# A change to a kernel

A Trainium2 kernel in Tile. Each change is traced through the code before it is run; then its result is given, and at the end why.

## The inputs

From the reference program:

~~~python
D_MODEL = 2048
BATCH = 1
SEQ = 512
DEPTH = 1
CHUNK = 64
MEM_TOKENS = 256
NORM_EPS = 1e-6
GDN_HEAD_DIM = 128
GDN_WIDTH = D_MODEL // 2
GDN_HEADS = GDN_WIDTH // GDN_HEAD_DIM
GDN_CONV = 4
GDN_COLS = 4 * GDN_WIDTH + 2 * GDN_HEADS
RWKV_HEAD_DIM = 64
RWKV_WIDTH = D_MODEL - GDN_WIDTH
RWKV_HEADS = RWKV_WIDTH // RWKV_HEAD_DIM
RWKV_DECAY_RANK = 64
RWKV_AAA_RANK = 64
RWKV_GATE_RANK = 160
RWKV_GN_EPS = 64e-5
RWKV_COLS = 3 * RWKV_WIDTH + RWKV_DECAY_RANK + RWKV_AAA_RANK + RWKV_GATE_RANK
IN_PROJ_COLS = GDN_COLS + RWKV_COLS
XA_HEADS = 4
XA_HEAD_DIM = D_MODEL // XA_HEADS
D_FF = 4 * D_MODEL
kernel_name = "hybrid_gdn_rwkv7_xattn_block"
~~~

The reference program's inputs, by name, type and shape:

~~~text
x: float32 [1, 512, 2048]
mem: float32 [1, 256, 2048]
norm_mix: float32 [1, 2048]
w_in: float32 [1, 2048, 7472]
gdn_conv_w: float32 [1, 4, 3072]
gdn_A_log: float32 [1, 8]
gdn_dt_bias: float32 [1, 8]
gdn_norm_w: float32 [1, 128]
rwkv_mu: float32 [1, 3360]
rwkv_w0: float32 [1, 1024]
rwkv_w2: float32 [1, 64, 1024]
rwkv_a0: float32 [1, 1024]
rwkv_a2: float32 [1, 64, 1024]
rwkv_g2: float32 [1, 160, 1024]
rwkv_k_k: float32 [1, 1024]
rwkv_k_a: float32 [1, 1024]
rwkv_r_k: float32 [1, 16, 64]
rwkv_ln_w: float32 [1, 1024]
rwkv_ln_b: float32 [1, 1024]
w_out: float32 [1, 2048, 2048]
norm_xattn: float32 [1, 2048]
norm_mem: float32 [1, 2048]
xattn_wq: float32 [1, 2048, 2048]
xattn_wk: float32 [1, 2048, 2048]
xattn_wv: float32 [1, 2048, 2048]
xattn_wo: float32 [1, 2048, 2048]
norm_mlp: float32 [1, 2048]
mlp_w_up: float32 [1, 2048, 8192]
mlp_w_down: float32 [1, 8192, 2048]
norm_final: float32 [2048]
~~~

## The kernel

This version passes the check below. Parts that the changes do not touch are left out, as marked.

~~~python
import math
from contextlib import ExitStack
import numpy as np
import concourse.bass as bass
import concourse.tile as tile
from concourse import mybir
F32 = mybir.dt.float32
F32R = mybir.dt.float32r
AF = mybir.ActivationFunctionType
ALU = mybir.AluOpType
AX = mybir.AxisListType
PSUM = bass.MemoryType.PSUM
DRAM = bass.MemoryType.DRAM
P = 128
T = 512
M = 256
KD = 16
GH = 8
NIN = 59
C = math.exp(-0.5)
CST = {}
_off = 0
for _n, _w in (("ident", 128), ("ones", 128), ("mA", 128),
               ("lv64", 2 * 64), ("cen", 64), ("sneg", 128), ("mbias", 128),
               ("rst64", 512)):
    CST[_n] = (_off, _w)
    _off += _w
NCST = _off
PRM = {}
_off = 0
for _n, _w in (("norm_mix", 16), ("norm_xattn", 16), ("norm_mem", 16), ("norm_mlp", 16),
               ("norm_final", 16), ("mu", 27), ("w0", 8), ("a0", 8), ("kk", 8), ("ka", 8),
               ("rk", 8), ("lnw", 8), ("lnb", 8), ("conv", 96), ("gnw", 1), ("dtb", 1),
# ... lines 34 to 37 left out
def constants():
    c = np.zeros((P, NCST), np.float32)
    def put(name, a):
        o, w = CST[name]
        c[:, o:o + w] = a
    i = np.arange(P)
    put("ident", np.eye(P))
    put("ones", 1.0)
    j = np.arange(64)
    st = (j[:, None] < j[None, :]).astype(np.float32)
    inc = (j[:, None] <= j[None, :]).astype(np.float32)
    put("mA", np.tile(np.concatenate([st, inc], 1), (2, 1)))
    def level(n, s):
        a = np.arange(n)
        blk = a[:, None] // (2 * s) == a[None, :] // (2 * s)
        return (blk & (a[:, None] % (2 * s) >= s) & (a[None, :] % (2 * s) < s)).astype(np.float32)
    put("lv64", np.concatenate([np.tile(level(64, 16 << l), (2, 1)) for l in range(2)], 1))
    put("cen", np.tile(np.eye(64) - 1.0 / 64, (2, 1)))
    put("sneg", -(i[:, None] < i[None, :]).astype(np.float32))
# ... lines 57 to 62 stand in the diff
    es = ExitStack()
    pc = es.enter_context(tc.tile_pool(name="pc", bufs=1))
    pd = es.enter_context(tc.tile_pool(name="pd", bufs=1, space=DRAM))
    ps = es.enter_context(tc.tile_pool(name="ps", bufs=1, space=PSUM))
    pw = es.enter_context(tc.tile_pool(name="pw", bufs=1))
    pa = es.enter_context(tc.tile_pool(name="pa", bufs=1))
    pq_cm = tc.tile_pool(name="pq", bufs=1)
    pq = pq_cm.__enter__()
    prm = pc.tile([P, NPRM], F32, name="prm")
    nc.sync.dma_start(prm, I["prm"])
    NC0 = 256
    cst0 = pc.tile([P, NC0], F32, name="cst0")
    cst = pq.tile([P, NCST - NC0], F32, name="cst")
    def K(name):
        o, w = CST[name]
        return cst0[:, o:o + w] if o < NC0 else cst[:, o - NC0:o - NC0 + w]
    def col(name, i=0):
        o, w = PRM[name]
        return prm[:, o + i:o + i + 1]
    def cols(name):
        o, w = PRM[name]
        return prm[:, o:o + w]
    ident, ones = K("ident"), K("ones")
    def cbias(v, nm):
        t = pc.tile([P, 1], F32, name=f"cb_{nm}")
        V.memset(t, float(v))
        return t
    b_eps6 = cbias(1e-6, "e6")
    b_gn = cbias(64e-5, "gn")
    b_one = cbias(1.0, "one")
    b_lq = cbias(-0.5 * math.log(128.0), "lq")
    def psb(nm, tag="mx", bufs=2):
        return tile_of(ps, [P, 512], F32, tag, nm, bufs)
    def mm(o, l, r, start=True, stop=True):
        PE.matmul(o, l, r, start=start, stop=stop)
    def rsq(o, x, scale, eps):
        S.activation(o, x, AF.Ln, bias=eps, scale=scale)
        S.activation(o, o, AF.Exp, scale=-0.5)
    def split(src, hi, lo, gain=None):
        if gain is None:
            S.copy(hi, src)
            V.tensor_tensor(out=lo, in0=src, in1=hi.bitcast(F32), op=ALU.subtract)
        else:
            S.activation(hi, src, AF.Copy, scale=gain)
            V.scalar_tensor_tensor(out=lo, in0=src, scalar=gain, in1=hi.bitcast(F32),
# ... lines 108 to 110 left out
    def wraw():
        wcnt[0] += 1
        return tile_of(pw, [P, 1024], F32, "wraw", f"wraw{wcnt[0]}", NWR)
    def wsplit():
        scnt[0] += 1
        return (tile_of(pw, [P, 1024], F32R, "whi", f"whi_{scnt[0]}", NWS),
                tile_of(pw, [P, 1024], F32R, "wlo", f"wlo_{scnt[0]}", NWS))
    def wload(src):
        raw = wraw()
        nc.sync.dma_start(raw if len(src.shape) == 2 else raw.rearrange("p (a b) -> p a b", b=P), src)
# ... lines 121 to 123 left out
    def gemm(pt, wsrc, nk, hi, lo):
        for h in range(nk // 8):
            wh, wl = wload(wsrc[:, h * 1024:(h + 1) * 1024] if nk > 8 else wsrc)
            for kk in range(8):
                k = h * 8 + kk
                sl = slice(kk * P, (kk + 1) * P)
# ... lines 130 to 132 left out
    clock = dict.fromkeys(("PE", "DVE", "ACT", "POOL", "SP"), 0.0)
    landed, seen, slot, holder, turns = {}, {}, {}, {}, {}
    state = {"table": "", "dma": 0.0, "shape": None}
    CROSS = 150.0
    def tile_of(pool, shape, dt, tag, nm, bufs):
        t = pool.tile(shape, dt, tag=tag, name=nm, bufs=bufs)
        turns[tag] = turns.get(tag, -1) + 1
        slot[t.tensor.name] = (tag, turns[tag] % bufs)
        holder[tag, turns[tag] % bufs] = t.tensor.name
        return t
# ... lines 143 to 147 left out
    class Lane:
        def __init__(self, eng, key, wait=0.0, margin=0.0):
            self.eng, self.key, self.slack = eng, key, (wait, margin)
        def __getattr__(self, nm):
            def op(*a, **k):
                aps = [x for x in list(a) + [k[n] for n in sorted(k) if n != "out"] if isinstance(x, bass.AP)]
                out = k["out"] if "out" in k else aps.pop(0)
                return self.key, nm, getattr(self.eng, nm), a, k, out, aps, self.slack
            return op
    SL, SM = Lane(nc.sync, "SP", wait=6000.0), Lane(nc.sync, "SP", margin=2500.0)
    DV, AC, GS, TE, SY = (Lane(e, k) for e, k in ((V, "DVE"), (S, "ACT"), (GP, "POOL"), (PE, "PE"), (nc.sync, "SP")))
    def cost(op):
        eng, nm, _, a, k, out, ins, _ = op
        n = out.free_size()
        if eng == "PE":
            l = ins[0]
            if l.dtype == F32R:
                return n * 0.417 + (13.3 if state["shape"] is None else 120.0)
            sh = (l.partition_size(), l.free_size())
            sw = 0 if state["shape"] == sh or sh == (128, 128) else 100
            if nm == "transpose":
                return sw + (110 if sh[0] > 64 else 40)
            if sh == (64, 64):
                return sw + (32 if op[5].tensor.name[:2] in ("ri", "gi", "pa", "pv", "pu", "pw", "pk") else 59)
            return sw + (115 if sh[0] < 128 and n == 128 else 2 * max(n * 0.84, 114))
        if eng == "DVE":
            if nm == "memset":
                return 60 + 0.3 * n
            if nm == "tensor_scalar":
                return 210 + 0.45 * n
            if nm == "tensor_tensor_scan":
                return 90 + 2.2 * n
            return 190 + 1.05 * n if nm == "scalar_tensor_tensor" else 154 + 1.05 * n
        if eng == "ACT":
            need = {AF.Tanh: "e", AF.Ln: "l", AF.Exp: "e"}.get(a[2] if len(a) > 2 else None)
            return (140 + 0.885 * n + 80 * sum(isinstance(x, bass.AP) for x in k.values())
                    + (40 if len(a) > 2 else 0) + (1283 if need and need != state["table"] else 0))
        if eng == "POOL":
            return 116 + 0.75 * n if nm == "memset" else 235 + 2.3 * n
        return 100.0
    def start(op):
        eng, out = op[0], where(op[5])
        t = clock[eng]
        for b, log in [(where(i), landed) for i in op[6]] + [(out, landed), (out, seen)]:
            x, by = log.get(b, (0.0, eng))
            if eng == "SP" and by == "DMA" and b == out and log is landed:
                continue
            t = max(t, x + op[7][0] + (0.0 if by == eng else CROSS))
        return t
    def issue(op):
# ... lines 198 to 203 stand in the diff
            size = math.prod(out.shape) * 4
            state["dma"] = max(state["dma"], t + 330) + size / 300
            t, eng = max(state["dma"] + 700, t + 2900) + slack[1], "DMA"
        else:
            t += d
            clock[eng] = t
        if eng == "PE":
            state["shape"] = None if ins[0].dtype == F32R else (ins[0].partition_size(), ins[0].free_size())
        if eng == "ACT" and len(a) > 2 and a[2] in (AF.Tanh, AF.Ln, AF.Exp):
            state["table"] = "l" if a[2] == AF.Ln else "e"
        landed[where(out)] = (t, eng)
        for i in ins:
            b = where(i)
            if seen.get(b, (0.0, 0))[0] < t:
                seen[b] = (t, eng)
    events = set()
    chains = []
    def chain(gen, rank, done=None):
        chains.append([gen, rank, done, None, None])
    def after(*ev):
        return lambda: ev in events
    def run():
        while chains:
            best = None
            for c in list(chains):
                while c[3] is None:
                    if c[4] is not None:
# ... lines 231 to 235 left out
                    except StopIteration:
                        chains.remove(c)
                        if c[2] is not None:
                            events.add(c[2])
# ... lines 240 to 244 left out
                if c[3] is None:
# ... lines 246 to 248 left out
                if best is None or key < best[0]:
# ... lines 250 to 257 left out
        yield AC.activation(o, x, AF.Ln, bias=eps, scale=scale)
# ... lines 259 to 262 left out
    def split_(src, hi, lo, gain=None):
        if gain is None:
            yield AC.copy(hi, src)
            yield DV.tensor_tensor(out=lo, in0=src, in1=hi.bitcast(F32), op=ALU.subtract)
        else:
            yield AC.activation(hi, src, AF.Copy, scale=gain)
            yield DV.scalar_tensor_tensor(out=lo, in0=src, scalar=gain, in1=hi.bitcast(F32),
                                          op0=ALU.mult, op1=ALU.subtract)
    lock = []
# ... lines 272 to 274 left out
        hi, lo = (tile_of(pm, [P, 512], F32R, t, f"{t}_{pt.tensor.name}", 1) for t in ("sumh", "suml"))
        yield from split_(sq, hi, lo)
        yield TE.matmul(pt, which, lo, start=True, stop=False)
        yield TE.matmul(pt, which, hi, start=False, stop=True)
        lock.pop()
    def act_tile(nm, dt=F32R):
# ... lines 281 to 285 left out
    pm_cm = tc.tile_pool(name="pm", bufs=1)
    pm = pm_cm.__enter__()
    cnt = [0]
    def tl(tag, w=512, bufs=1, shape=None):
        cnt[0] += 1
        return tile_of(pm, shape or [P, w], F32, tag, f"{tag}_{cnt[0]}", bufs)
# ... lines 292 to 311 left out
    def rawload(i):
# ... lines 313 to 315 left out
        o = raws[i] if len(wq[i][1].shape) == 2 else raws[i].rearrange("p (a b) -> p a b", b=M)
        return SY.dma_start(o, wq[i][1])
    def loader():
        w = nm = 0
        for i, (kind, _) in enumerate(wq):
            yield lambda: i in raws
            if kind == "w":
                if w in (2, 3):
                    hi, lo = (tile_of(pm, [P, 1024], F32R, t, f"w{t}", 1) for t in ("BK", "AR", "GA", "GB")[2 * w - 4:2 * w - 2])
# ... lines 325 to 329 left out
                if w in piece:
                    yield after("piece", w)
                    yield from split_(raws[i][:, 512:], hi[:, 512:], lo[:, 512:])
                else:
                    yield from split_(raws[i], hi, lo)
# ... lines 335 to 337 left out
            else:
                yield from (memory if kind == "m" else squares)(nm % 4, raws[i])
                nm += 1
# ... lines 341 to 344 left out
    def consts():
        yield lambda: len(xr) == KD
        yield SY.dma_start(cst0, I["cst"][:, 0:NC0])
        yield SY.dma_start(cst, I["cst"][:, NC0:])
        events.add(("consts",))
    def late(i):
        yield lambda: len(xr) == KD and i - 1 in raws
        yield rawload(i)
    def pieces():
        for i in piece:
            halves[i] = hi, lo = wsplit()
            yield from split_(piece[i], hi[:, 0:512], lo[:, 0:512])
            events.add(("piece", i))
    def half(i):
        return lambda: i in halves and (i not in piece or ("piece", i) in events)
    xhi, xlo = [], []
    acc = tl("r")
    xr = {}
    XA = 8
    def xload(k):
        xr[k] = tl(("gq", "gk", "gv", "gz", "gkn", "gqn", "gEs", "gEG", "gqd", "gAq", "gkt", "tA", "E2", "k", "kp", "Kt")[k])
        return SY.dma_start(xr[k], I["xT"][:, k, :])
    def xin():
        for k in range(KD):
            hi, lo = act_tile(f"xhi{k}"), act_tile(f"xlo{k}")
            yield from split_(xr[k], hi, lo, col("norm_mix", k))
            xhi.append(hi)
            xlo.append(lo)
            if k + XA < KD:
                yield xload(k + XA)
    def xsum():
        yield AC.activation(rstd[:, 0:1], b_one, AF.Ln)
        for k in range(KD):
            yield lambda: len(xhi) > k
            if k == 0:
                yield AC.activation(acc, xr[k], AF.Square)
            else:
                sq = short()
                yield AC.activation(sq, xr[k], AF.Square)
                yield DV.tensor_tensor(out=acc, in0=acc, in1=sq, op=ALU.add)
        yield after("consts")
        pt = psb("pss", "scr", 1)
        yield TE.matmul(pt, ones, acc, start=True, stop=True)
        yield from rsq_(rstd, pt, 1.0 / 2048, b_eps6)
    dp = pq.tile([P, 28], F32, name="dp")
    omu, nA = dp[:, 0:27], dp[:, 27:28]
    hw0, ha0, hka, hgnw, hconv = (cols(n) for n in ("w0", "a0", "ka", "gnw", "conv"))
    onesr = pq.tile([P, P], F32R, name="onesr")
    bonesr = pq.tile([P, P], F32R, name="bonesr")
    def derived():
        yield DV.tensor_scalar(out=omu, in0=cols("mu"), scalar1=-1.0, scalar2=1.0, op0=ALU.mult, op1=ALU.add)
        for t in (hw0, ha0, hka, hgnw, hconv):
            yield DV.tensor_scalar(out=t, in0=t, scalar1=0.5, scalar2=None, op0=ALU.mult)
        yield after("consts")
        yield DV.tensor_copy(onesr, ones)
        yield DV.memset(bonesr.bitcast(F32), 0.0)
        for h in (slice(0, 64), slice(64, 128)):
            yield DV.tensor_copy(bonesr[h, h], ones[h, h])
    ybuf = [pm.tile([P, 515], F32, name=f"y{i}") for i in range(NY)]
    yfree = list(range(NY))
    ys = {}
    def evict(n, pt):
        yield after("rstd")
        yield lambda: bool(yfree)
        b = yfree.pop(0)
        yield DV.tensor_tensor(out=ybuf[b][:, 3:515], in0=pt, in1=rstd, op=ALU.mult)
        ys[n] = b
        events.add(("py", n))
# ... lines 413 to 433 left out
    def projections():
# ... lines 435 to 453 left out
        for i, (n, h) in enumerate(kpo):
# ... lines 455 to 470 left out
            khl.append(t)
            chain(kevict(n, pt, t[:, 0:M], t[:, M:2 * M]), 0)
        for i in range(2 * KD):
            n, g = i // 2, i % 2
            yield after("kp", KD - 2 + i) if i < 2 else after("kq", i - 2)
# ... lines 476 to 478 left out
            for hh, pt in enumerate(pts):
                for d in range(4):
                    k = g * 8 + hh * 4 + d
                    sl = slice((hh * 4 + d) * P, (hh * 4 + d + 1) * P)
                    ab = [TE.matmul(pt, wh[:, sl], khl[k], start=d == 0, stop=d == 3),
                          TE.matmul(pt[:, 0:M], wl[:, sl], khl[k][:, 0:M], start=False, stop=False)]
# ... lines 485 to 487 left out
    def kevict(n, pt, hi, lo):
        if n == 0:
            yield after("mrs")
        else:
            yield after("kp", n - 1)
        u, t, mw = rstd[:, M:2 * M], ybuf[macc[0]][:, 0:M], ybuf[macc[0]][:, M:2 * M]
        yield AC.copy(u, pt[:, M:2 * M])
        yield DV.tensor_tensor(out=t, in0=pt[:, 0:M], in1=u, op=ALU.add)
        yield DV.tensor_tensor(out=t, in0=t, in1=mw, op=ALU.mult)
        yield from split_(t, hi, lo)
        events.add(("kp", n))
        if n == KD - 1:
            yield after("mrs", 1)
            yfree.append(macc[0])
    def qevict(i, pts):
        yield lambda: bool(yfree)
        b = yfree.pop(0)
        for hh, pt in enumerate(pts):
            o = ybuf[b][:, hh * M:(hh + 1) * M]
            yield AC.copy(o, pt[:, 0:M])
            yield DV.tensor_tensor(out=o, in0=o, in1=pt[:, M:2 * M], op=ALU.add)
        events.add(("kq", i))
        yield SY.dma_start(KQd[i // 2][:, i % 2 * 512:i % 2 * 512 + 512], ybuf[b][:, 0:512])
        yfree.append(b)
    def shiftmix(n, mi, o):
        yield after("py", n)
        y = ybuf[ys[n]]
        yield AC.activation(o, y[:, 2:514], AF.Copy, scale=col("mu", mi))
        yield DV.scalar_tensor_tensor(out=o, in0=y[:, 3:515], scalar=omu[:, mi:mi + 1],
                                      in1=o, op0=ALU.mult, op1=ALU.add)
        yfree.append(ys.pop(n))
    wa = pq.tile([P, T], F32, name="wa")
    sgh, sgl, sst = (pq.tile([P, T], F32R, name=n) for n in ("sgh", "sgl", "sst"))
    RT = pq.tile([P, 4, 3, 8], F32, name="RT")
    Rd = pd.tile([64, T], F32, name="Rd", tag="Rd")
    def rows():
        R = tl("gE")
        yield DV.memset(R, 0.0)
        rs128 = tl("bon")
        g8 = slice(32, 40)
        b8 = slice(64, 72)
        yield after("rstd")
        yield AC.activation(nA, col("alog"), AF.Exp)
        yield DV.tensor_scalar(out=nA, in0=nA, scalar1=-1.0, scalar2=None, op0=ALU.mult)
        yield DV.memset(rs128[g8, :], 1.0)
        for c in range(4):
            yield DV.memset(rs128[g8, c * P:c * P + 1], 0.0)
        yield after("derived")
        yield from shiftmix(0, 0, wa)
        yield AC.activation(wa[0:64, :], wa[0:64, :], AF.Tanh)
        sg1, y2 = tl("gAq"), tl("gkt")
        yield from shiftmix(1, 1, sg1)
        yield AC.activation(sg1, sg1, AF.Tanh, scale=0.5)
        yield DV.tensor_scalar(out=sg1, in0=sg1, scalar1=0.5, scalar2=0.5, op0=ALU.mult, op1=ALU.add)
        yield from split_(sg1, sgh, sgl)
        events.add(("lowrank",))
        yield from shiftmix(2, 2, y2)
        yield AC.activation(y2[0:32, :], y2[0:32, :], AF.Tanh, scale=0.5)
        yield AC.activation(R[b8, :], y2[b8, :], AF.Tanh, scale=0.5)
        yield DV.tensor_scalar(out=y2[0:32, :], in0=y2[0:32, :], scalar1=0.5, scalar2=0.5,
                               op0=ALU.mult, op1=ALU.add)
        yield AC.copy(sst[0:32, :], y2[0:32, :])
        yield AC.copy(sst[64:96, :], y2[0:32, :])
        yield DV.tensor_tensor(out=y2[0:32, :], in0=y2[0:32, :], in1=sst[0:32, :].bitcast(F32), op=ALU.subtract)
        yield AC.copy(sst[32:64, :], y2[0:32, :])
        x_, e_ = short(t="st"), tl("gkn")
        yield DV.tensor_scalar(out=x_[g8, :], in0=y2[g8, :], scalar1=col("dtb")[g8, :], scalar2=None, op0=ALU.add)
        yield DV.scalar_tensor_tensor(out=e_[g8, :], in0=x_[g8, :], scalar=-1.0, in1=x_[g8, :],
                                      op0=ALU.mult, op1=ALU.min)
        yield AC.activation(e_[g8, :], e_[g8, :], AF.Exp)
        yield AC.activation(e_[g8, :], e_[g8, :], AF.Ln, bias=b_one[g8, :])
        yield DV.scalar_tensor_tensor(out=x_[g8, :], in0=x_[g8, :], scalar=0.0, in1=e_[g8, :],
                                      op0=ALU.max, op1=ALU.add)
        yield DV.tensor_scalar(out=x_[g8, :], in0=x_[g8, :], scalar1=nA[g8, :], scalar2=None, op0=ALU.mult)
        yield DV.tensor_tensor_scan(out=R[g8, :], data0=rs128[g8, :], data1=x_[g8, :], initial=0.0,
                                    op0=ALU.mult, op1=ALU.add)
        R3 = R.rearrange("p (c t) -> p c t", t=P)
        tail = tl("gqn")
        t3 = tail.rearrange("p (c t) -> p c t", t=P)
        yield DV.tensor_tensor(out=t3[g8], in0=R3[g8, :, P - 1:P].broadcast_to([8, 4, P]),
                               in1=R3[g8], op=ALU.subtract)
        yield AC.activation(R[96:104, :], tail[g8, :], AF.Exp)
        yield DV.tensor_scalar(out=R[b8, :], in0=R[b8, :], scalar1=0.5, scalar2=0.5, op0=ALU.mult, op1=ALU.add)
        pt = psb("prt", "scg", 1)
        for c in range(4):
            yield TE.transpose(pt[:, c * P:(c + 1) * P], R[:, c * P:(c + 1) * P], ident)
        yield SY.dma_start(Rd, R[32:96, :])
        yield DV.tensor_copy(RT, pt.rearrange("p (c a b) -> p c a b", a=4, b=32)[:, :, 1:4, 0:8])
    hA, hB = HALF = slice(0, 64), slice(64, 128)
    solving = []
    TAU = [0] * 4 + [1] * 4
    def pairs(*lists):
        for i in range(0, max(map(len, lists)), 2):
            for l in lists:
                yield from l[i:i + 2]
    WTz = pq.tile([P, 7, P], F32, name="WTz")
    BTz = pq.tile([P, 7, P], F32, name="BTz")
    TtG = pq.tile([P, 4, P], F32, name="TtG")
# ... lines 586 to 604 left out
    def inverse_blocks(nm, store, m, tags, temps, ready, out, moved=False):
# ... lines 606 to 630 left out
        for t, dst in (("T", Tm), ("U", Tt)):
            full = views(bg[m, t])[0]
            n = m // 2
            for z in (0, 1):
                if t == "T" or not moved:
                    yield SM.dma_start(dst[HALF[z]], full[:, z * n:z * n + n, :])
                else:
                    for c in (0, n // 2):
                        yield SM.dma_start(dst[HALF[z ^ (c > 0)], c:c + n // 2, :],
                                           full[:, z * n + c:z * n + c + n // 2, :])
        out += [Tm, Tt]
    def inverse_levels(nm, Tm, Tt, N3, tags, big):
# ... lines 643 to 645 left out
        def prod(a, b, out, l, r):
            return TE.matmul(out[HALF[b]], l[HALF[a]], r[HALF[a]], start=True, stop=True)
        for l in range(2):
            mk = K("lv64")[:, l * 64:(l + 1) * 64].unsqueeze(1).broadcast_to([P, 2, 64])
            xt = tl(tags[0])
            X = v(xt)
            px = [psb(f"{nm}x{l}", "mg"), psb(f"{nm}w{l}", "mg")]
            pr = lambda c, r: prod(r, r ^ c // 2, col64(px[c // 2], c % 2), N3[:, c, r * 64:r * 64 + 64], Tm[:, c, :])
            yield from pairs([pr(*x) for x in L], [pr(*x) for x in H])
            for f in (0, 1):
                yield DV.tensor_tensor(out=X[:, f * 2:f * 2 + 2], in0=v(px[f])[:, 0:2], in1=mk, op=ALU.mult)
            A, B = psb(f"{nm}u{l}", "mg"), psb(f"{nm}t{l}", "mg")
            tx = lambda c, a, b, o, n: prod(a, b, col64(o, n), Tt[:, c, :], X[:, c, :])
            xt_ = lambda c, a, b, o, n: prod(a, b, col64(o, n), X[:, c, :], Tt[:, c, :])
            if l == 0:
                yield from pairs([tx(c, r, r, A, 4 + c) for c, r in L] + [xt_(c, r, r, A, c) for c, r in L + H],
# ... lines 662 to 665 left out
                for a, b, x in ((hA, hB, 64), (hB, hA, 0)):
                    yield AC.copy(big[b, 2:4, x:x + 64], Tt[a, 2:4])
        yield from pairs([p for c in (0, 1) for p in (tx(c, 0, 0, A, c), xt_(c, 1, 1, A, c))],
                         [p for c in (2, 3) for p in (tx(c, 1, 0, B, c - 2), xt_(c, 0, 1, B, c - 2))])
        for f, pt in ((0, A), (2, B)):
            yield DV.tensor_tensor(out=Tm[hA, f:f + 2], in0=Tm[hA, f:f + 2], in1=v(pt)[hA, 0:2], op=ALU.add)
        for f, pt, x in ((0, A, Tt[hB, 0:2]), (2, B, big[hB, 2:4, 64:128])):
            yield DV.tensor_tensor(out=big[hB, f:f + 2, 64:128], in0=x, in1=v(pt)[hB, 0:2], op=ALU.add)
        ys_ = [prod(0, 1, col64(B, 4 + c), N3[:, c, 64:128], Tm[:, c, :]) for c in range(4)]
        us = [xt_(c, c // 2, 0, (A, B)[c // 2], 2 + c % 2) for c in (0, 2, 1, 3)]
        for p in zip(us, ys_):
            yield from p
        Y = xt[:, 256:512]
        yield DV.tensor_copy(Y[hB], B[hB, 256:512])
        for f, pt, x in ((0, A, Tt[hA, 0:2]), (2, B, big[hA, 2:4, 0:64])):
            yield DV.tensor_tensor(out=big[hA, f:f + 2, 0:64], in0=x, in1=v(pt)[hA, 2:4], op=ALU.add)
        for c in range(4):
            yield TE.matmul(col64(A, 4 + c)[hA], Y[hB, c * 64:(c + 1) * 64], big[hB, c, 64:128], start=True, stop=True)
        yield DV.tensor_copy(big[hA, :, 64:128], v(A[:, 256:512])[hA])
    def rwkv(j):
        base = 3 + 7 * j
        js = slice(j * P, (j + 1) * P)
        lw = tl("lw", P)
        yield SM.dma_start(lw, I["w2a2"][:, js])
        c3 = lambda a: a.rearrange("p (c t) -> p c t", t=64)
        yield after("lowrank")
        yield after("zeros")
        pW, pA = psb(f"pW{j}"), psb(f"pA{j}")
        yield TE.matmul(pW, lw[0:64, :], wa[0:64, :], start=True, stop=True)
        yield TE.matmul(pA, lw[64:128, :], wa[64:128, :], start=True, stop=True)
        tw = short()
        yield AC.activation(tw, pW, AF.Tanh, scale=0.5, bias=hw0[:, j:j + 1])
        tA = tl("tA")
        yield AC.activation(tA, pA, AF.Tanh, scale=0.5, bias=ha0[:, j:j + 1])
        yield DV.tensor_scalar(out=tw, in0=tw, scalar1=-0.5 * C, scalar2=-0.5 * C, op0=ALU.mult, op1=ALU.add)
        Lg = short()
        yield DV.tensor_tensor_scan(out=Lg, data0=K("rst64"), data1=tw, initial=0.0, op0=ALU.mult, op1=ALU.add)
        E1 = tl("E1", shape=[P, 8, 65])
        yield DV.memset(E1[:, :, 0:1], 1.0)
        yield AC.activation(E1[:, :, 1:65], c3(Lg), AF.Exp)
        E2 = tl("E2")
        yield AC.activation(E2, Lg, AF.Exp, scale=-1.0)
        k_ = tl("k")
        yield from shiftmix(base + 1, 4 + 3 * j, k_)
        sq = short()
        yield AC.activation(sq, k_, AF.Square, scale=col("kk", j))
        pn = psb(f"pn{j}")
        yield from sums_(pn, bonesr, sq)
        kp = tl("kp")
        yield DV.tensor_scalar(out=kp, in0=tA, scalar1=-1.0, scalar2=hka[:, j:j + 1], op0=ALU.add, op1=ALU.mult)
        yield DV.scalar_tensor_tensor(out=kp, in0=kp, scalar=1.0, in1=k_, op0=ALU.add, op1=ALU.mult)
        yield from rsq_(sq, pn, 1.0, b_eps6)
        kk = short()
        yield DV.scalar_tensor_tensor(out=kk, in0=k_, scalar=col("kk", j), in1=sq, op0=ALU.mult, op1=ALU.mult)
        r_ = tl("r")
        yield from shiftmix(base, 3 + 3 * j, r_)
        v_ = tl("v")
        yield from shiftmix(base + 2, 5 + 3 * j, v_)
        if j:
            yield after("po", j - 1)
        lam = tl("lam", 8, 2)
        yield DV.tensor_copy(lam.unsqueeze(2), E1[:, :, 64:65])
        BK = tl("BK", shape=[P, 8, 2, 64])
        kE = short()
        yield DV.scalar_tensor_tensor(out=kE, in0=kk, scalar=0.5, in1=E2, op0=ALU.mult, op1=ALU.mult)
        AR = tl("AR", shape=[P, 8, 2, 64])
        yield DV.scalar_tensor_tensor(out=AR[:, :, 0, :], in0=c3(kk), scalar=-1.0, in1=E1[:, :, 0:64],
                                      op0=ALU.mult, op1=ALU.mult)
        yield DV.tensor_tensor(out=AR[:, :, 1, :], in0=c3(r_), in1=E1[:, :, 1:65], op=ALU.mult)
        for h, a, b in ((hA, 0, 1), (hB, 1, 0)):
            yield DV.scalar_tensor_tensor(out=BK[h, :, a, :], in0=c3(tA)[h], scalar=1.0, in1=c3(kE)[h],
                                          op0=ALU.add, op1=ALU.mult)
            yield DV.tensor_tensor(out=BK[h, :, b, :], in0=c3(kp)[h], in1=c3(E2)[h], op=ALU.mult)
        flat = lambda a: a.rearrange("p a b -> p (a b)")
        G = [tl(f"G{nm}", shape=[P, 8, P]) for nm in "AB"]
        GA, GB = G
        for q in range(2):
            pgs = [psb(f"pg{nm}{j}_{q}") for nm in "AB"]
            for c in range(4):
                for pg, h in zip(pgs[::-1], (hB, hA)):
                    yield TE.matmul(pg[:, c * P:(c + 1) * P], flat(BK[h, q * 4 + c]), flat(AR[h, q * 4 + c]),
                                    start=True, stop=True)
            for pg, g in zip(pgs, G):
                yield DV.tensor_tensor(out=g[:, q * 4:q * 4 + 4, :], in0=pg.rearrange("p (c t) -> p c t", t=P),
                                       in1=K("mA").unsqueeze(1).broadcast_to([P, 4, P]), op=ALU.mult)
        def store(full):
            yield SY.dma_start(full[:, 0:8, :], GA[hA, :, 0:64])
            yield SY.dma_start(full[:, 8:16, :], GB[hB, :, 0:64])
        inv = []
        chain(inverse_blocks(f"ri{j}", store, 16, ("k", "r", "E2"), lambda: (short(), short(240)), lambda: True, inv,
                             True), 1, ("ri", j))
        yield DV.scalar_tensor_tensor(out=kp, in0=r_, scalar=col("rk", j), in1=kp, op0=ALU.mult, op1=ALU.mult)
        pb = psb(f"pb{j}")
        yield from sums_(pb, bonesr, kp)
        if j:
            yield after("end", j - 1)
        bon = tl("bon")
        yield DV.tensor_tensor(out=bon, in0=pb, in1=v_, op=ALU.mult)
        events.add(("bon", j))
        CS = [slice(c * 64, (c + 1) * 64) for c in range(8)]
        L4, H4 = [(h, c) for c in range(4) for h in (0, 1)], [(h, c) for c in range(4, 8) for h in (0, 1)]
        def prod(a, b, out, l, r):
            return TE.matmul(out[HALF[b]], l[HALF[a]], r[HALF[a]], start=True, stop=True)
        Kt = tl("Kt")
        pks = [psb(f"pk{nm}_{j}") for nm in "AB"]
        for c in range(8):
            for h, pk in zip((hB, hA), pks[::-1]):
                yield TE.transpose(pk[:, CS[c]], flat(BK[h, c]), ident[h, h])
        for h, x, y, pk in ((hA, 0, hB, pks[0]), (hB, 64, hA, pks[1])):
# ... lines 775 to 778 left out
        pv = psb(f"pv{j}")
        pat = [psb(f"pat{j}"), psb(f"pau{j}", "scr", 1)]
        tr = lambda h, c: prod(h, h ^ TAU[c], pat[TAU[c]][:, CS[c % 4]], AR[:, c, 0, :], ident[:, HALF[h]])
        vs = [prod(h, 1 - h, pv[:, CS[c]], v_[:, CS[c]], K("cen")) for h, c in L4 + H4]
        yield from pairs([tr(*x) for x in L4], vs)
        yield from (tr(*x) for x in H4)
        UV = tl("BK", shape=[P, 2, 512])
        U, VV = UV[:, 0], UV[:, 1]
        yield AC.copy(VV, pv)
        At = tl("kp")
        for f in (0, 1):
            yield AC.copy(At[:, f * 256:f * 256 + 256], pat[f][:, 0:256])
        pak, pkv = [psb(f"pak{j}"), psb(f"pal{j}", "scr", 1)], psb(f"pkv{j}")
        kv = lambda h, c: prod(1 - h, 1 - h ^ (1 - TAU[c]), pak[1 - TAU[c]][:, CS[c % 4]], G[h][:, c, 0:64], VV[:, CS[c]])
        yield from pairs([kv(*x) for x in H4], [kv(*x) for x in L4] +
                         [prod(1 - h, h, pkv[:, CS[c]], Kt[:, CS[c]], VV[:, CS[c]]) for h, c in (L4 + H4)[:14]])
        AkV = tl("tA")
        for f in (0, 1):
            yield AC.copy(AkV[:, f * 256:f * 256 + 256], pak[1 - f][:, 0:256])
        Qs = tl("Qs")
        yield DV.tensor_tensor(out=c3(Qs)[:, 1:8], in0=c3(pkv)[:, 0:7],
                               in1=lam[:, 0:7].unsqueeze(2).broadcast_to([P, 7, 64]), op=ALU.mult)
# ... lines 801 to 804 left out
        yield after("ri", j)
        Tt = inv[1]
        Tm = inv[0]
        for l in range(2):
            X = c3(tl("k"))
            mk = K("lv64")[:, l * 64:(l + 1) * 64].unsqueeze(1).broadcast_to([P, 4, 64])
            px = [psb(f"ri{j}x{l}"), psb(f"ri{j}w{l}")]
            pr = lambda h, c: prod(h, h ^ TAU[c], px[TAU[c]][:, CS[c % 4]], G[h][:, c, 0:64], Tm[:, c, :])
            yield from pairs([pr(*x) for x in L4], [pr(*x) for x in H4])
            for f in (0, 1):
                yield DV.tensor_tensor(out=X[:, f * 4:f * 4 + 4], in0=c3(px[f])[:, 0:4], in1=mk, op=ALU.mult)
            p2 = psb(f"ri{j}u{l}")
            up = [prod(h ^ TAU[c], h ^ TAU[c], p2[:, CS[c]], X[:, c, :], Tt[:, c, :]) for h, c in L4 + H4]
            if l == 0:
                p1 = [psb(f"ri{j}s{l}", "scr", 1), psb(f"ri{j}t{l}")]
                pr = lambda h, c: prod(h ^ TAU[c], h, p1[TAU[c]][:, CS[c % 4]], Tt[:, c, :], X[:, c, :])
                yield from pairs([pr(*x) for x in L4] + up, [pr(*x) for x in H4])
                for f in (0, 1):
                    c = slice(f * 4, f * 4 + 4)
                    yield DV.tensor_tensor(out=Tm[:, c], in0=Tm[:, c], in1=c3(p1[f])[:, 0:4], op=ALU.add)
            else:
                pov = psb(f"pov{j}")
# ... lines 827 to 833 stand in the diff
        l, r = ([p for x in z for p in pr(*x)] for z in (L4, H4))
        yield from pairs(l[0::2] + l[5::2], r[0::2] + r[1::2])
        for h in (0, 1):
            for f in (0, 1):
                c = slice(f * 4 or 1, f * 4 + 4)
                yield AC.copy(WTz[HALF[h], c.start - 1:c.stop - 1, h * 64:h * 64 + 64],
                              c3(pq_[f])[HALF[h], c.start - f * 4 + 4:8])
        for f in (0, 1):
            yield DV.tensor_copy(U[:, f * 256:f * 256 + 256], pq_[f][:, 0:256])
        if j < 7:
            chain(rwkv(j + 1), 3)
        lgs = tile_of(pm, [P, 3 * P], F32R, "lgs", f"lgs{j}", 1)
        yield AC.copy(lgs[0:96, 0:2 * P], lg[0:96, :])
        yield AC.copy(lgs[96:128, 0:P], lg[96:128, 0:P])
        yield DV.tensor_tensor(out=lgs[:, 2 * P:3 * P], in0=lg[:, 0:P], in1=lgs[:, 0:P].bitcast(F32), op=ALU.subtract)
        yield DV.tensor_tensor(out=lgs[64:96, P:2 * P], in0=lg[64:96, P:2 * P], in1=lgs[64:96, P:2 * P].bitcast(F32),
                               op=ALU.subtract)
        for c in range(7):
            if c > 0:
                p1 = psb(f"rs1_{j}_{c}", "scr", 1)
                yield TE.matmul(p1[:, 0:64], WTz[:, c - 1, :], Qs[:, CS[c]], start=True, stop=True)
                yield DV.tensor_tensor(out=U[:, CS[c]], in0=p1[:, 0:64], in1=U[:, CS[c]], op=ALU.add)
            p3 = psb(f"rs3_{j}_{c}", "scr", 1)
            lm, nx = lam[:, c:c + 1], CS[c + 1]
            if c > 0:
                yield DV.scalar_tensor_tensor(out=Qs[:, nx], in0=Qs[:, CS[c]], scalar=lm, in1=Qs[:, nx],
                                              op0=ALU.mult, op1=ALU.add)
            yield TE.matmul(p3[:, 0:64], BTz[:, c, :], U[:, CS[c]], start=True, stop=True)
            yield DV.scalar_tensor_tensor(out=Qs[:, nx], in0=p3[:, 0:64], scalar=lm, in1=Qs[:, nx],
                                          op0=ALU.mult, op1=ALU.add)
        p1 = psb(f"rs1_{j}_7", "scr", 1)
# ... lines 865 to 878 stand in the diff
        pvr = psb(f"pvr{j}", "scr", 1)
        yield from sums_(pvr, bonesr, sq)
        yield from rsq_(sq, pvr, 1.0 / 64, b_gn)
        pg = psb(f"pgt{j}", "scr", 1)
        gh, gl, gs = lgs[:, 0:P], lgs[:, 2 * P:3 * P], lgs[0:96, P:2 * P]
        for n, (l, r) in enumerate(((gh, sgh), (gh, sgl), (gl, sgh), (gs, sst[0:96]))):
            yield TE.matmul(pg, l, r, start=n == 0, stop=n == 3)
        yield DV.tensor_tensor(out=cen, in0=cen, in1=sq, op=ALU.mult)
        yield AC.activation(cen, cen, AF.Identity, scale=col("lnw", j), bias=col("lnb", j))
        yield DV.tensor_tensor(out=cen, in0=cen, in1=bon, op=ALU.add)
        yield DV.tensor_tensor(out=cen, in0=pg, in1=cen, op=ALU.mult)
        events.add(("end", j))
        yield SL.dma_start(mixd[8 + j], cen)
    def gdn(h):
# ... lines 893 to 895 left out
        def conv(i, s, tag):
            yield after("py", base + i)
# ... lines 898 to 904 left out
            yfree.append(ys.pop(base + i))
# ... lines 906 to 909 left out
        def normed(x, bias, tag, nm):
            sq = gsh()
            yield AC.activation(sq, x, AF.Square)
            pn = psb(f"gn{h}_{nm}", "mg")
            yield from sums_(pn, onesr, sq)
            yield from rsq_(sq, pn, 1.0, b_eps6, bias)
# ... lines 916 to 918 left out
        yield after("rows")
        yield after("zeros")
        E, B = tl("gE"), tl("gqd")
        yield SL.dma_start(E, Rd[h:h + 1, :].broadcast_to([P, T]))
        yield SL.dma_start(B, Rd[32 + h:33 + h, :].broadcast_to([P, T]))
# ... lines 924 to 928 left out
        for c in range(4):
            cs = slice(c * P, (c + 1) * P)
# ... lines 931 to 934 left out
        yield GS.tensor_tensor(out=c3(Es), in0=c3(E), in1=K("sneg").unsqueeze(1).broadcast_to([P, 4, P]), op=ALU.mult)
        kn = yield from normed(k_, None, "gkn", 0)
        kb = tl("gk")
        yield DV.tensor_tensor(out=kb, in0=kn, in1=B, op=ALU.mult)
        pkk = psb(f"pkk{h}", "mg")
        for c in range(4):
            cs = slice(c * P, (c + 1) * P)
            yield TE.matmul(pkk[:, cs], kn[:, cs], kb[:, cs], start=True, stop=True)
        NTm = Es
        yield DV.tensor_tensor(out=NTm, in0=pkk, in1=Es, op=ALU.mult)
# ... lines 945 to 953 left out
        yield DV.tensor_tensor(out=wd, in0=kb, in1=EG, op=ALU.mult)
        yield DV.tensor_tensor(out=qd, in0=qn, in1=EG, op=ALU.mult)
        pqk = psb(f"pqk{h}", "mg")
        for c in range(4):
            cs = slice(c * P, (c + 1) * P)
            yield TE.matmul(pqk[:, cs], kn[:, cs], qn[:, cs], start=True, stop=True)
        Aq = tl("gAq")
        yield DV.tensor_tensor(out=Aq, in0=pqk, in1=E, op=ALU.mult)
        pkt = psb(f"pkt{h}", "mg")
        for c in range(4):
            cs = slice(c * P, (c + 1) * P)
            yield TE.transpose(pkt[:, cs], kn[:, cs], ident)
        kt = tl("gkt")
        yield DV.tensor_tensor(out=c3(kt), in0=c3(pkt), in1=RT[:, :, 2, h:h + 1].broadcast_to([P, 4, P]), op=ALU.mult)
# ... lines 968 to 970 left out
        for c in range(4):
            cs = slice(c * P, (c + 1) * P)
            yield TE.transpose(pvt[:, cs], v_[:, cs], ident)
        vb = tl("gv")
        yield DV.tensor_tensor(out=c3(vb), in0=c3(pvt), in1=RT[:, :, 1, h:h + 1].broadcast_to([P, 4, P]), op=ALU.mult)
# ... lines 976 to 978 left out
        yield AC.activation(zt, z, AF.Tanh, scale=0.5)
        zs = tl("gz")
        yield DV.scalar_tensor_tensor(out=zs, in0=zt, scalar=1.0, in1=z, op0=ALU.add, op1=ALU.mult)
# ... lines 982 to 987 left out
        for c in range(4):
            cs = slice(c * P, (c + 1) * P)
# ... lines 990 to 1008 left out
        po = psb(f"gpo{h}", "scg", 1)
        for c in range(4):
            cs = slice(c * P, (c + 1) * P)
# ... lines 1012 to 1021 left out
        yield DV.tensor_tensor(out=o, in0=o, in1=sq, op=ALU.mult)
        yield DV.scalar_tensor_tensor(out=o, in0=o, scalar=hgnw, in1=zs, op0=ALU.mult, op1=ALU.mult)
# ... lines 1024 to 1082 left out
    ph = es.enter_context(tc.tile_pool(name="ph", bufs=1, reuse_waits="tile"))
    hres = [ph.tile([P, T], F32, tag=f"h{k}", name=f"h{k}", bufs=1) for k in range(16)]
    def btile(nm, dt=F32R):
# ... lines 1086 to 1094 left out
    def put(i, k, src):
        t = comb[i][k]
        S.copy(t[:, HA], src)
        V.tensor_tensor(out=t[:, HB], in0=src, in1=t[:, HA].bitcast(F32), op=ALU.subtract)
    def sub(o, a, b):
        V.tensor_tensor(out=o, in0=a, in1=b, op=ALU.subtract)
# ... lines 1101 to 1114 left out
    def strassen(nm, pool, src, ks, done, used=None, first=False, wide=(), sums=None):
        w = len(ks) * P
        def raw(p_, tag, bufs, i):
            cnt[0] += 1
            r = p_.tile([P, 1024], F32, tag=tag, name=f"{tag}_{cnt[0]}", bufs=bufs)[:, 0:w] \
                if p_ is pw else p_.tile([P, pool[1]], F32, tag=tag, name=f"{tag}_{cnt[0]}", bufs=bufs)[:, 0:w]
# ... lines 1121 to 1148 left out
        def add(o, a, b, op=ALU.add):
            V.tensor_tensor(out=o, in0=a, in1=b, op=op)
# ... lines 1151 to 1262 left out
        for mt, pt in enumerate(banks.pop(n)):
# ... lines 1264 to 1311 left out
    for p in range(8):
        xs = [None, None]
        def used(i):
# ... lines 1315 to 1320 left out
            elif i == T2 and p == 0:
                spread((B21, 6), (B21, 7))
                sqsum.append(ph.tile([P, T], F32, tag="acc", name="acc1", bufs=1))
# ... lines 1324 to 1351 left out
        V.tensor_scalar(out=rcol, in0=rcol, scalar1=512.0 ** -0.5, scalar2=None, op0=ALU.mult)
        V.tensor_scalar(out=nrcol, in0=rcol, scalar1=-1.0, scalar2=None, op0=ALU.mult)
# ... lines 1354 to 1428 left out
        V.tensor_tensor(out=hres[n], in0=hres[n], in1=pt, op=ALU.add)
# ... lines 1430 to 1444 left out
    pu_cm = tc.tile_pool(name="pu", bufs=1, reuse_waits="tile")
    pu = pu_cm.__enter__()
# ... lines 1447 to 1525 left out
        pt = psb("pss3")[:, HA]
        mm(pt, ones, acc[:, half], start=True, stop=False)
        mm(pt, ones, sq, start=False, stop=True)
# ... lines 1529 to 1531 left out
        V.scalar_tensor_tensor(out=h, in0=h, scalar=col("norm_final", n), in1=rstd[:, half],
                               op0=ALU.mult, op1=ALU.mult)
# ... lines 1534 to 1562 left out
def layout(inputs):
# ... lines 1564 to 1587 left out
    def put(name, arr, rows=slice(0, P)):
        o, n = PRM[name]
        prm[rows, o:o + n] = arr
# ... lines 1591 to 1647 left out
~~~

## The check

Each version is built for the chip and then run in the instruction-level simulator with its race detector on. The run must end, and the outputs must be finite and agree with the reference within bounds. A version can fail by a data race, a semaphore race, a deadlock, NaN or inf, wrong values, a read of memory that it has not written, or a refusal by the build. The simulator fills memory that was never written with NaN and refuses most reads of bytes that still belong to an earlier tile. Tile gives a tile its slot at its first write; tiles of one tag take their slots in the order in which the code first writes them, while other ready work may be reordered; a deadlock over slots is found when the kernel is built.

## Change 1, to the kernel above

~~~diff
--- before.py
+++ after.py
@@ -57,6 +57,7 @@
     put("mbias", np.where(i[:, None] <= i[None, :], 1e30, -1e30))
     put("rst64", np.tile((np.arange(512) % 64 != 0).astype(np.float32), (P, 1)))
     return c
+PLAN=[]
 def build(tc, I, out):
     nc = tc.nc
     V, S, GP, PE = nc.vector, nc.scalar, nc.gpsimd, nc.tensor
@@ -198,6 +199,7 @@
         eng, nm, f, a, k, out, ins, slack = op
         t = start(op)
         d = cost(op)
+        PLAN.append((eng, clock[eng], t, d, out.tensor.name))
         f(*a, **k)
         if eng == "SP":
             clock[eng] = t + (620 if any(x.tensor.name[:2] in ("bg", "nd") for x in [out] + ins) else 330)
@@ -827,7 +829,9 @@
                 yield from pairs(up, [prod(1 - h, h, pov[:, CS[c]], VV[:, CS[c]], G[h][:, c, 64:128]) for h, c in L4 + H4])
             yield DV.tensor_tensor(out=Tt, in0=Tt, in1=c3(p2), op=ALU.add)
         ov = tl("Kt")
-        yield AC.copy(ov, pov)
+        SWAP = ((slice(0, P), slice(0, P), slice(0, 256)), (hA, hB, slice(256, 512)), (hB, hA, slice(256, 512)))
+        for o, i, c in SWAP:
+            yield AC.copy(ov[i if c.start else o, c], pov[o, c])
         pq_ = [psb(f"pu{j}"), psb(f"pwt{j}")]
         pr = lambda h, c: (prod(h ^ TAU[c], h, pq_[TAU[c]][:, CS[c % 4]], Tt[:, c, :], AkV[:, CS[c]]),
                            prod(h ^ TAU[c], h, pq_[TAU[c]][:, CS[c % 4 + 4]], At[:, CS[c]], Tt[:, c, :]))
@@ -865,14 +869,16 @@
         yield TE.matmul(p1[:, 0:64], WTz[:, 6, :], Qs[:, CS[7]], start=True, stop=True)
         yield DV.tensor_tensor(out=U[:, CS[7]], in0=p1[:, 0:64], in1=U[:, CS[7]], op=ALU.add)
         po = psb(f"po{j}", "scr", 1)
-        for c in range(7, 0, -1):
-            for a in HALF:
-                yield TE.matmul(po[a, CS[c]], Qs[a, CS[c]], AR[a, c, 1, :], start=c == 7, stop=False)
-        for c in range(8):
-            for a, g in zip(HALF, G):
-                yield TE.matmul(po[a, CS[c]], U[a, CS[c]], g[a, c, 64:128], start=False, stop=c == 7)
+        oq = lambda h, c: TE.matmul(po[HALF[h ^ TAU[c]], CS[c]], Qs[HALF[h], CS[c]], AR[HALF[h], c, 1, :],
+                                    start=c == 7, stop=False)
+        ou = lambda h, c: TE.matmul(po[HALF[h ^ TAU[c]], CS[c]], U[HALF[h], CS[c]], G[h][HALF[h], c, 64:128],
+                                    start=False, stop=c == 7)
+        of = lambda f, *cs: [f(h, c) for c in cs for h in (0, 1)]
+        yield from pairs(of(oq, 7, 6, 5, 4), of(oq, 3, 2, 1) + of(ou, 0))
+        yield from pairs(of(ou, 4, 5, 6, 7), of(ou, 1, 2, 3))
         cen = short(t="st")
-        yield DV.tensor_tensor(out=cen, in0=po, in1=ov, op=ALU.add)
+        for o, i, c in SWAP:
+            yield DV.tensor_tensor(out=cen[o, c], in0=po[i, c], in1=ov[i, c], op=ALU.add)
         events.add(("po", j))
         sq = tl("Qs")
         yield AC.activation(sq, cen, AF.Square)
~~~

### Trace

1. Hunks in order.
- Hunk 1 adds the Python list `PLAN`; no device memory.
- Hunk 2 appends a tuple to `PLAN` in `issue`; host side only.
- Hunk 3 defines `SWAP` and replaces one ScalarE copy `pov` → `ov` (tag "Kt") by three, with the partition halves exchanged in columns 256:512.
- Hunk 4 sends the `po` matmuls (tag "scr", one bank) to `HALF[h ^ TAU[c]]`, reorders them through `pairs`, and splits the add into `cen` into three VectorE instructions.

2. `PLAN.append((eng, clock[eng], t, d, out.tensor.name))`: `eng` is still the lane key here, a key of `clock`, since it becomes "DMA" only further down. `out.tensor.name` is used the same way in `cost`. It emits no instruction.

3. The copies into `ov`, expression `ov[i if c.start else o, c]` from `pov[o, c]`:
- Entry 1: `c.start` = 0, so `ov[0:128, 0:256]` = `pov[0:128, 0:256]`.
- Entry 2: o = hA, i = hB, so `ov[64:128, 256:512]` = `pov[0:64, 256:512]`.
- Entry 3: `ov[0:64, 256:512]` = `pov[64:128, 256:512]`.
All 128 × 512 elements of `ov` are written. `pov` is fully written by `prod(1 - h, h, pov[:, CS[c]], ...)` over `L4 + H4`, head h in `HALF[h]`. A ScalarE copy that shifts partitions by 64 is the form of `AC.copy(big[b, 2:4, x:x + 64], Tt[a, 2:4])`; here it is a PSUM read and an SBUF write, both legal for ScalarE. After it, chunks 4 to 7 of head h sit in `HALF[h ^ 1]`.

4. Placement in `po`. `TAU` = [0,0,0,0,1,1,1,1] and `CS[c]` = c·64..(c+1)·64, so chunks 4 to 7 are columns 256:512 and head h goes to `HALF[h ^ 1]`; chunks 0 to 3 stay in `HALF[h]`. This agrees with the `ov` layout of step 3. Operands `Qs`, `AR`, `U`, `G[h]` are read at `HALF[h]` exactly as before. Output partitions start at 0 or 64, which are legal column tile positions.

5. The adds. Entry 1: `cen[:, 0:256]` = `po` + `ov`. Entry 2: `cen[hA, 256:512]` = `po[hB]` + `ov[hB]`, which holds head 0. Entry 3 gives head 1 into hB. The swap is undone and all of `cen` is written before `AC.activation(sq, cen, AF.Square)`. Each instruction has one PSUM input and one SBUF input starting at the same partition, so it is not the two-SBUF-input hang case. `events.add(("po", j))` still follows the last add.

6. Issue order. `pairs` takes two entries from each list in turn. First call: list 1 is oq for c = 7, 6, 5, 4, list 2 is oq for c = 3, 2, 1 and then ou(0); 8 entries each. Written as (h, c):
oq(0,7) oq(1,7) | oq(0,3) oq(1,3) | oq(·,6) | oq(·,2) | oq(·,5) | oq(·,1) | oq(·,4) | ou(·,0).
Second call, 8 and 6 entries: ou(·,4) | ou(·,1) | ou(·,5) | ou(·,2) | ou(·,6) | ou(·,3) | ou(·,7).
Count: 14 oq and 16 ou, the same 30 matmuls as before. The Trainium skill, "PSUM — Partial Sum Buffer", states that matmuls start and complete in program order.

7. Written-bits. oq(0,7) has `start=True` and writes hB (0 ^ 1), clearing the bits of the bank on partitions 64 to 127. oq(1,7) clears 0 to 63. Both come first, so every bit is clear except columns 448:512. oq for c = 1 to 6 overwrites on clear bits. ou(·,0) overwrites columns 0:64, where no oq exists. ou for c = 1 to 7 follows its oq, because all oq are in the first call, and adds. ou(·,7) with `stop=True` is last. Do stale bits or unwritten columns remain? No: each half and each chunk is covered, and the arithmetic matches the old version.

8. Row tiles against the bank. The row tile is where the operands start, `HALF[h]`; the column tile is the output half. Old code: row a always wrote half a, so each quadrant of `po` had one row tile. New code, the first four:
- oq(0,7): rows 0:64 → partitions 64:128, columns 448:512.
- oq(1,7): rows 64:128 → partitions 0:64.
- oq(0,3): rows 0:64 → partitions 0:64, columns 192:256.
- oq(1,3): rows 64:128 → partitions 64:128.
Do two row tiles write one bank × quadrant? oq(1,7) and oq(0,3) are adjacent, use different row tiles and both write partitions 0:64 of the bank of `po`. oq(0,7) and oq(1,3) also use different row tiles and both write 64:128. Middle: oq(1,3) writes hB from rows 64:128, then oq(0,6) writes hB from rows 0:64. Last: ou(1,3) writes hB from row tile 1, then ou(0,7) writes hB from row tile 0.

9. Is that pair ordered? The Trainium skill, "TensorE: Matmul & The Clock Gate", states that matmuls on different tiles run concurrently with starts a few nanoseconds apart, so program order does not keep them from overlapping. The PSUM page cited above states that two TensorE writes from different row tiles of one tiling mode into one bank × quadrant collide, disjoint columns giving no protection, and that software must synchronise them. The columns differ (448:512 against 192:256), so no data dependency links the pair, and all inputs are ready before the first matmul. Tile gives two TensorE instructions queue order only, and the code adds no wait. The Python `run` loop may place another chain's matmul between some pairs, but the code adds no wait for them, and the pattern repeats at every pair boundary for each j.

10. The printed code keeps this rule elsewhere by giving swapped chunks their own PSUM tile: `pat[TAU[c]]`, `px[TAU[c]]`, `p1[TAU[c]]`, `pq_[TAU[c]]`. In `pak[1 - TAU[c]]` and `pkv` each half also has one row tile. `po = psb(f"po{j}", "scr", 1)` is a single bank that now holds both TAU = 0 and TAU = 1 chunks, interleaved. In `inverse_levels`, `A` takes mixed row tiles on one half only in phases separated by VectorE work, and `B` keeps one row tile on each half; part of that is left out and decides nothing here.

11. Remaining places. No pool, tag or size changes, so space is the same. The first write of `ov` and of `po` stay at the same points, so slot order holds. The three copies and three adds touch disjoint regions, and Tile orders them against their producers and readers.

12. Weighing. Layout, coverage and accumulation close in steps 3 to 7, so values would be right if the matmuls were serial. The open fault is step 8: adjacent matmuls from row tiles 0 and 64 writing the same quadrants of the single `po` bank with nothing between them, first at oq(1,7) and oq(0,3) in `rwkv(0)`. It arises from the emitted order itself. The forecast is a PSUM bank conflict reported as a race; a refusal at build time for the same cause ranks second, and a pass, if the detector does not flag the pairing, third.

Verdict before the run: it fails with a data race (chance of passing: 17 in 100).

### Result

The version failed with a data race.

~~~text
PsumBankConflict: PSUM bank conflict (core 0): PE WRITE(po0_1767) and the earlier PE WRITE(po0_1767) both use PSUM bank 4, partitions 0-31, and nothing orders them: the earlier instruction is PE instruction #844 and engine PE is only synchronized with PE instructions through #835. PSUM collision: two Tensor Engine matmuls from different row tiles (stationary operands at SBUF partitions 64 and 0, tiling mode 64x64) write the same PSUM bank quadrant (partitions 0-63 and 0-63) without ordering. The PE array runs different row tiles of one tiling mode concurrently; on trn2 this is NRT error 1004 (PSUM_COLLISION) at 4 or more fp32 columns per matmul and silently wrong sums at 1-2 columns.
Prior Instruction I-1769 :  PE Matmult out=[dt.float32@po0_1767_set+448:[[512, 64], [1, 64]]] in=[dt.float32@AR_60_854_set+66496:[[1024, 64], [1, 64]], dt.float32@Qs_75_1160_set+33216:[[512, 64], [1, 64]]] start_tensor_calc=True stop_tensor_calc=False tile_size=(64, 64) tile_position=(64, 0) 
Current Instruction I-1770 :  PE Matmult out=[dt.float32@po0_1767_set+192:[[512, 64], [1, 64]]] in=[dt.float32@AR_60_854_set+448:[[1024, 64], [1, 64]], dt.float32@Qs_75_1160_set+192:[[512, 64], [1, 64]]] start_tensor_calc=False stop_tensor_calc=False tile_size=(64, 64) tile_position=(0, 0) 
~~~

## Trying a fix

Step 8 found this: PE WRITE(po0_1767) I-1769 at +448 is oq(1,7) from rows 64, I-1770 at +192 is oq(0,3) from rows 0, both on partitions 0-63 of bank 4. Each TAU needs its own bank, as `p1` has.

~~~diff
--- before.py
+++ after.py
@@ -869,9 +869,9 @@
         yield TE.matmul(p1[:, 0:64], WTz[:, 6, :], Qs[:, CS[7]], start=True, stop=True)
         yield DV.tensor_tensor(out=U[:, CS[7]], in0=p1[:, 0:64], in1=U[:, CS[7]], op=ALU.add)
-        po = psb(f"po{j}", "scr", 1)
-        oq = lambda h, c: TE.matmul(po[HALF[h ^ TAU[c]], CS[c]], Qs[HALF[h], CS[c]], AR[HALF[h], c, 1, :],
-                                    start=c == 7, stop=False)
-        ou = lambda h, c: TE.matmul(po[HALF[h ^ TAU[c]], CS[c]], U[HALF[h], CS[c]], G[h][HALF[h], c, 64:128],
-                                    start=False, stop=c == 7)
+        po = [psb(f"po{j}", "scr", 1), psb(f"pp{j}")]
+        oq = lambda h, c: TE.matmul(po[TAU[c]][HALF[h ^ TAU[c]], CS[c]], Qs[HALF[h], CS[c]], AR[HALF[h], c, 1, :],
+                                    start=c % 4 == 3, stop=False)
+        ou = lambda h, c: TE.matmul(po[TAU[c]][HALF[h ^ TAU[c]], CS[c]], U[HALF[h], CS[c]], G[h][HALF[h], c, 64:128],
+                                    start=False, stop=c % 4 == 3)
         of = lambda f, *cs: [f(h, c) for c in cs for h in (0, 1)]
         yield from pairs(of(oq, 7, 6, 5, 4), of(oq, 3, 2, 1) + of(ou, 0))
@@ -879,5 +879,5 @@
         cen = short(t="st")
         for o, i, c in SWAP:
-            yield DV.tensor_tensor(out=cen[o, c], in0=po[i, c], in1=ov[i, c], op=ALU.add)
+            yield DV.tensor_tensor(out=cen[o, c], in0=po[c.start > 0][i, c], in1=ov[i, c], op=ALU.add)
         events.add(("po", j))
         sq = tl("Qs")
~~~

Every quadrant of each bank now has one row tile. In the orders printed, chunks 3 and 7 come first and last in their banks, so both groups start on cleared bits and stop on their last matmul. No bank is added: the second tile takes an existing "mx" slot. The risk is the slot order there, because `rwkv(j + 1)` already takes `pW`, `pA` and `pn` from it, but their readers need nothing from `po`. A pass is likely. Chance of passing: 85 in 100.

The patched version passed the check.

The run confirms that two PSUM tiles clear the conflict, with values in bounds and the added "mx" use building without a slot deadlock; the patched version was not run on a chip. This cures the fault and keeps the swapped halves and the issue order. It gives up one "mx" slot while `pp{j}` lives. "Each TAU needs its own bank" is too strong: a VectorE read of one group before the other's first matmul would also order them.

## Why change 1 failed

The rule comes from the Trainium skill, "PSUM — Partial Sum Buffer": matmuls from different row tiles of one tiling mode must not write one bank × quadrant without synchronisation. Before the change `po[a, CS[c]]` took its operands from the same half `a`, so queue order was enough. A chip would be harmed: at 64 columns per matmul the skill page gives error 1004.

The trace in hindsight. Step 8 decided it, and step 9 showed that only queue order lay between the two matmuls. The remark in step 10 on `A` and `B` in `inverse_levels` rested in part on left-out lines, as it said. The result settles the doubts of step 12: the build did not refuse, and the detector flags the pairing. The value reasoning of steps 3 to 7 for the single bank is not run; the patched version keeps the `SWAP` layout and the issue order over two banks, and its outputs agree.

To carry over. When a change moves matmul outputs to another partition half or interleaves matmuls into one PSUM tile, list the operand start partition against the output quadrants for each matmul. No bank × quadrant may be written from two row tiles of one tiling mode without synchronisation; a PSUM tile for each pairing avoids it.
